# A change to a kernel

A Trainium2 kernel in raw Bass. Each change is traced through the code before it is run; then its result is given, and at the end why.

## The inputs

From the reference program:

~~~python
D_MODEL = 1024
BATCH = 1
SEQ = 256
DEPTH = 2
GRID_W = 64
CTX_LEN = 256
N_MIXERS = 2
N_RET_LAYERS = (DEPTH + 1) // 2
N_DIFF_LAYERS = DEPTH // 2
RET_HEADS = 4
RET_DK = D_MODEL // RET_HEADS
RET_DV = 2 * RET_DK
RET_CHUNK = 128
RET_IN = 2 * RET_HEADS * RET_DK + 3 * RET_HEADS * RET_DV
DIFF_HEADS = 8
DIFF_D = D_MODEL // (2 * DIFF_HEADS)
DIFF_Q_BLOCK = 128
FFN_HIDDEN = ((8 * D_MODEL // 3 + 127) // 128) * 128
CONV_W = 3
ROPE_BASE = 10000.0
EPS = 1e-6
DEPTH_2 = 1
HEAD_DIM = 64
N_HEADS_A = 8
N_HEADS_B = 8
D_A = N_HEADS_A * HEAD_DIM
D_B = N_HEADS_B * HEAD_DIM
N_IDX_HEADS = 8
IDX_DIM = 64
D_RNN = 512
N_RNN_BLOCKS = 8
RNN_BLOCK = D_RNN // N_RNN_BLOCKS
CONV_WIDTH = 4
LRU_C = 8.0
D_FF = 4 * D_MODEL
MOBA_BLOCK = 256
MOBA_TOPK = 3
DSA_MAX_TOPK = 256
Q_BLOCK = 128
N_BUCKETS = 32
MAX_DISTANCE = 128
N_BRANCHES = 3
N_ATTN_HEADS = N_HEADS_A + N_HEADS_B
NEG = -1e30
D_IN = sum(IN_SPLITS)
IN_OFFSETS = tuple(int(o) for o in np.cumsum(IN_SPLITS)[:-1])
def setup_inputs(seed=0):
    out = dict(first_inputs(seed))
    for name, value in second_inputs(seed + 1).items():
        if name != "x":
            out[name + "_2"] = value
    return out
def setup_inputs(seed=0):
    import zlib
    import numpy as np
    out = dict(_drawn_inputs(seed))
    spreads = {}
    factors = {'diff_lq1': 2.963,
     'diff_lk1': 4.29,
     'diff_lq2': 2.922,
     'diff_lk2': 3.953,
     'ffn_conv_b': 5.168,
     'b_r_2': 8.0,
     'b_i_2': 4.522}
    for name, (base, spread) in spreads.items():
        noise = np.random.default_rng([zlib.crc32(name.encode()), seed]).standard_normal(out[name].shape)
        drawn = base * np.exp(spread * noise) if base else spread * noise
        out[name] = __import__('jax').numpy.asarray(drawn.astype(out[name].dtype))
    for name, factor in factors.items():
        out[name] = (out[name] * factor).astype(out[name].dtype)
    return out
~~~

## The kernel

This version passes the check below. Parts that the changes do not touch are left out, as marked.

~~~python
import math
from contextlib import ExitStack
import numpy as np
import concourse.bass as bass
from concourse import mybir
ALU = mybir.AluOpType
ACT = mybir.ActivationFunctionType
AX = mybir.AxisListType
F32 = mybir.dt.float32
F32R = mybir.dt.float32r
BF16 = mybir.dt.bfloat16
P = 128
# ... lines 13 to 29 left out
SLOTS = 4
# ... lines 31 to 40 left out
    half = width // 2
# ... lines 42 to 143 left out
def build(nc, a, out):
    ctx = ExitStack()
    with ctx:
# ... lines 147 to 184 left out
        ps = ctx.enter_context(nc.psum_tensor("ps", [P, 8, 512], F32))
# ... lines 186 to 281 left out
        def score_base(i, h, t, heads_q, heads_v):
            return heads_q if (i, h, t) == (LAST, 0, 0) else heads_v + score_bank(i, h, t)
        LAST = DH // 2 - 1
# ... lines 285 to 318 left out
        vec_own = sem("vec_own")
# ... lines 320 to 340 left out
        rows_done, tile_done = sem("rows_done"), sem("tile_done")
# ... lines 342 to 348 left out
        half_done, y_squared = sem("half_done"), sem("y_squared")
# ... lines 350 to 370 left out
        dy_turned, dyt_hi, dyt_lo = sem("dy_turned"), sem("dyt_hi"), sem("dyt_lo")
# ... lines 372 to 508 left out
        def _(pe):
# ... lines 510 to 520 left out
            def units(fresh=False):
                s = S.next()
                for j in range(SLOTS):
# ... lines 524 to 526 left out
                    yield j
# ... lines 528 to 561 left out
            def step_down(bank0, tiles, first, last, late=True, kt=None, half=False, src=None, finish=False, apart=False):
# ... lines 563 to 566 left out
                for p, some in enumerate(passes):
# ... lines 568 to 570 left out
                    for j in range(SLOTS):
# ... lines 572 to 586 left out
                        elif j == SLOTS - 1:
                            mm.then_inc(rows_done, 1)
# ... lines 589 to 664 left out
            def dense_first(half):
                G.next()
                S.next()
                for j in range(SLOTS):
                    pe.wait_ge(lo_done, j + 1)
                    for z in range(2):
                        pe.wait_ge(part_low, 2 * j + z + 1 if j == 0 else 2 * j + 2)
                        for i in range(4):
# ... lines 673 to 681 left out
                            yield j, z, i
# ... lines 683 to 707 left out
            def dense_tokens(half):
                G.next()
                base = S.next() * SLOTS
                for j in range(SLOTS):
# ... lines 712 to 718 left out
                    yield j
            def dense_qk(half):
                G.next()
                base = S.next() * SLOTS
                for j in range(SLOTS):
# ... lines 724 to 728 left out
                    yield j
# ... lines 730 to 846 left out
            def project_rows(half, part):
                for s in range(RH):
                    x = A.next()
                    base = S.next() * SLOTS
                    for j in range(SLOTS):
# ... lines 852 to 860 left out
                        yield s, j
# ... lines 862 to 884 left out
            def dense_features(half, passes=((0, TOK),), fresh=0):
# ... lines 886 to 889 left out
                for x, (c, n) in enumerate(passes):
                    for j in range(SLOTS):
# ... lines 892 to 902 left out
                        yield SLOTS * x + j
# ... lines 904 to 945 left out
            def project_parts(x_half, c_half):
# ... lines 947 to 967 left out
                for tiles in ((0,), (1,), (2, 3)):
                    for j in range(SLOTS):
# ... lines 970 to 977 left out
                        elif j == SLOTS - 1:
                            mm.then_inc((tile_done, rows_done)[tiles[0]], 1)
                        yield tiles[0] // 2, j
# ... lines 981 to 987 left out
            heads_v = 4 - heads_q
# ... lines 989 to 998 left out
            def score(i, h, t):
# ... lines 1000 to 1012 left out
                b = score_base(i, h, t, heads_q, heads_v)
# ... lines 1014 to 1026 left out
                mm.then_inc(dprob_turned, 1)
            def values(i, heads=range(2)):
                pe.wait_ge(dpt_ready, 2 * i + heads[-1] + 1)
                pe.wait_ge(emptied, values_group[0])
                for h in heads:
                    for t in range(2):
                        for k in range(4):
                            mm = pe.matmul(ps[:, heads_v + value_bank(i, h), t * P:(t + 1) * P], dpt[:, h, k, t * P:(t + 1) * P],
                                           dvs[i % 2][:, k, h * P:(h + 1) * P], start=k == 0, stop=k == 3)
                    mm.then_inc(dvalued, 1)
            def turn_dy(i, heads=range(2)):
                pe.wait_ge(dy_ready, 2 * i + heads[-1] + 1)
                for h in heads:
                    for t in range(2):
                        mm = pe.transpose(ps[:, heads_v + turned_bank(i, h), h * SEQ + t * P:h * SEQ + (t + 1) * P], dy[:, h, t, :], ident[:, :])
                mm.then_inc(dy_turned, 1)
            values_group = [0]
            def project_qk(i):
                g = G.next()
                if i:
                    pe.wait_ge(dqkt_ready, 2 * i)
                    if i > 1:
                        pe.wait_ge(dpt_ready, 2 * i - 2)
                else:
                    pe.wait_ge(emptied, g - 2)
                    pe.wait_ge(part_read, 1)
                    pe.wait_ge(part_odd, 5 * SLOTS)
                base = S.next() * SLOTS
                passes = ((0, 1, 2, 3),) if i else ((0, 1), (2, 3))
                for x, tiles in enumerate(passes):
                    for j in range(SLOTS):
                        pe.wait_ge(lo_done, base + j + 1)
                        if not i:
                            pe.wait_ge(part_low, (4 + x) * SLOTS + j + 1)
                        unit_h, unit_l = (wh[:, j, :], wl[:, j, :]) if i else ahead_unit(j)
                        for k in range(2):
                            f = 2 * j + k
                            for t in tiles:
                                c = 0 if t < 2 else 256
# ... lines 1066 to 1071 stand in the diff
            def project_v(i):
                g = G.next()
                if i:
                    pe.wait_ge(dexp_done, 4 * i)
                else:
                    pe.wait_ge(emptied, g - 1)
                for j in units():
                    for k in range(2):
                        f = 2 * j + k
                        for t in range(4):
                            mm = three(ps[:, heads_v + t, 0:256],
                                       uh[:, f, t * P:(t + 1) * P], ul[:, f, t * P:(t + 1) * P],
                                       wh[:, j, k * 256:(k + 1) * 256], wl[:, j, k * 256:(k + 1) * 256],
                                       f == 0, f == KD - 1)
                    mm.then_inc(unit_used, 1)
                    yield j
                values_group[0] = g + 1
            def attend_early(p, j):
                if j == 0:
# ... lines 1091 to 1101 stand in the diff
                for c in range(2):
                    for j in units:
                        k = SLOTS + j
                        mm = three(ps[:, heads_q + 2 + c, :], ah8[:, k, P:2 * P], al8[:, k, P:2 * P],
                                   wh[:, j, c * 512:(c + 1) * 512], wl[:, j, c * 512:(c + 1) * 512], k == 0, k == KD - 1)
                        if c:
                            mm.then_inc(unit_used, 1)
                        elif j == units[-1]:
                            mm.then_inc(half_done, 1)
            def project_heads():
                G.next()
                pe.wait_ge(dqkt_ready, DH)
                pe.wait_ge(dexp_done, 4 * LAST + 1)
                for s in range(2):
                    base = S.next() * SLOTS
                    for half in (range(0, 2), range(2, 4)):
                        apart = s == 1 and half[0] == 2
                        for z in ((0,), (1,)) if apart else ((0, 1),):
                            if z == (1,):
                                heads_apart(half)
                                continue
                            for j in half:
                                pe.wait_ge(lo_done, base + j + 1)
                                k = 4 * s + j
                                pe.wait_ge(dyt_lo, LAST + 1 + k % 2 if apart else k // 2 + 1)
                                for t in z:
                                    for c in range(2):
                                        mm = three(ps[:, heads_q + 2 * t + c, :], ah8[:, k, t * P:(t + 1) * P], al8[:, k, t * P:(t + 1) * P],
                                                   wh[:, j, c * 512:(c + 1) * 512], wl[:, j, c * 512:(c + 1) * 512], k == 0, k == KD - 1)
                                    if t == 0 and not apart:
                                        yield k - 0.5
                                if 1 in z:
                                    mm.then_inc(unit_used, 1)
                                elif j == 3:
                                    mm.then_inc(rows_done, 1)
                                if not apart:
                                    yield k
            for i in range(DH // 2):
                for j in project_qk(i):
                    if i:
                        attend_early(i - 1, j)
                    elif j == 2:
                        pe.wait_ge(y_gated, 8)
                        turn_part(10, norm_b[1][2:4], heads_v)
# ... lines 1146 to 1155 left out
            for k in project_heads():
# ... lines 1157 to 1161 left out
                elif k == 2:
                    turn_dprob(LAST, 0, heads_v + 2)
                elif k == 3:
                    turn_dprob(LAST, 1, heads_v)
# ... lines 1166 to 1216 left out
                hb = open_group()
                for j in units():
                    for k in range(2):
                        for m in range(4):
                            f, o = 2 * j + k, k * 512 + m * P
                            mm = three(ps[:, hb + m, 0:SEQ], wh[:, j, o:o + P], wl[:, j, o:o + P], uh[:, f, 0:SEQ], ul[:, f, 0:SEQ],
                                       f == 0, f == KD - 1)
                    mm.then_inc(unit_used, 1)
                    if j == 0:
                        turn_tokens(half, kept)
            turn_normed(5, 8, 3)
            with pe.Fori(0, 5) as i:
                S.enter(i, 2)
                G.enter(i, 2)
                step_features(SEQ, fresh=True)
                step_features(SEQ)
            S.leave(5)
            G.leave(5)
            step_features(SEQ)
            project(2, 6, half=True, apart=True)
            turn_first()
            first_by_tiles(first_unit)
            def mix_step(kind, fresh=False):
                g = G.next()
                half = 4 * (g % 2)
                pe.wait_ge(emptied, g - 1)
                for j in units(fresh):
                    for k in range(2):
                        f = 2 * j + k
                        if kind == "f":
                            for m in range(4):
                                o = k * 512 + m * P
                                mm = three(ps[:, half + m, 0:SEQ], wh[:, j, o:o + P], wl[:, j, o:o + P],
                                           uh[:, f, 0:SEQ], ul[:, f, 0:SEQ], f == 0, f == KD - 1)
                        elif kind == "kw":
                            mm = three(ps[0:72, half, 0:SEQ], wh[:, j, k * 72:(k + 1) * 72], wl[:, j, k * 72:(k + 1) * 72],
                                       uh[:, f, 0:SEQ], ul[:, f, 0:SEQ], f == 0, f == KD - 1)
                        else:
# ... lines 1255 to 1260 stand in the diff
                pe.wait_ge(emptied, G.now() - 1)
            def head_rows(h):
                return slice(64 * (h % 2), 64 * (h % 2) + 64), h // 2
            def turn_wi(half):
                for t in range(2):
                    mm = pe.transpose(ps[:, half, t * 8:(t + 1) * 8], kwt[64:72, t * P:(t + 1) * P], ident[64:72, 64:72])
                mm.then_inc(wi_turned, 1)
            def index_scores(t, n, half):
                for h in range(8):
                    r, m = head_rows(h)
                    c = ((h % 2) * 4 + h // 2) * n
                    mm = pe.matmul(ps[:, half + c // 512, c % 512:c % 512 + n], qkt5[r, 4, m, t * P:(t + 1) * P],
                                   (kwt, kit)[h % 2][r, 0:n], start=True, stop=True)
                mm.then_inc(idx_scored, 1)
            def recurrent_gates(half):
                pe.wait_ge(mix_loaded, 64)
                pe.wait_ge(xcv_ready, 1)
                for z in range(2):
                    for b in range(8):
                        r, m = slice(64 * (b % 2), 64 * (b % 2) + 64), b // 2
                        mm = pe.matmul(ps[r, half + 2 * z + m // 2, (m % 2) * SEQ:(m % 2 + 1) * SEQ], wri[r, z, m, :],
                                       xcv[r, m, :], start=True, stop=True)
                mm.then_inc(rnn_summed, 1)
            def attend_scores(n, half):
                z, g = n // 2, n % 2
                for t, bank, n in ((1, 0, SEQ), (0, 2, P)):
                    for x in range(4):
                        r, m = head_rows(4 * g + x)
                        i = x // 2
                        mm = pe.matmul(ps[:, half + bank + x % 2, i * n:(i + 1) * n], qkt5[r, 2 * z, m, t * P:(t + 1) * P],
                                       qkt5[r, 2 * z + 1, m, 0:n], start=True, stop=True)
                mm.then_inc(mix_scored, 1)
            def turn_probabilities(n, half):
                pe.wait_ge(prob_ready, n + 1)
                e = lg[:, n % 2, :]
                for x in range(4):
                    o = (x % 2) * SEQ
                    pe.transpose(ps[:, half + x // 2, o:o + P], e[:, 1024 + x * P:1024 + (x + 1) * P], ident[:, :])
# ... lines 1299 to 1329 left out
                    other_emptied()
                    attend_scores(1, o)
                elif j == 2:
                    pe.wait_ge(mix_taken, 2)
                    turn_probabilities(0, o)
            pts_taken(1)
            for j, o in mix_step("kw"):
                if j == 1:
                    other_emptied()
                    attend_values(0, o + 3)
            pe.wait_ge(yab_lo, 1)
            for j, o in mix_step("f"):
                if j == 0:
                    other_emptied()
                    turn_wi(o)
                elif j == 1:
                    pe.wait_ge(wi_kept, 1)
                    turn_probabilities(1, o)
                elif j == 2:
                    attend_values(1, o + 3)
            pe.wait_ge(yab_lo, 2)
            for j, o in mix_step("f"):
                if j == 0:
                    other_emptied()
                    index_scores(1, SEQ, o)
                elif j == 2:
                    pe.wait_ge(idx_taken, 1)
                    index_scores(0, P, o)
            pe.wait_ge(idx_taken, 2)
            for _ in mix_step("f"):
                pass
            for _ in mix_step("t"):
                pass
            for j, o in mix_step("t"):
                if j == 0:
                    other_emptied()
                    attend_scores(2, o)
            pe.wait_ge(mix_taken, 3)
            for j, o in mix_step("t"):
# ... lines 1369 to 1375 stand in the diff
            for j, o in mix_step("t"):
                if j == 0:
                    other_emptied()
                    attend_values(2, o + 3)
                elif j == 2:
                    turn_probabilities(3, o)
            pts_taken(4)
            pe.wait_ge(yab_lo, 3)
            for j, o in mix_step("t"):
                if j == 0:
                    other_emptied()
                    attend_values(3, o + 3)
                elif j == 1:
                    pe.wait_ge(yab_lo, 4)
                    recurrent_gates(o)
            pe.wait_ge(rnn_taken, 1)
            for _ in mix_step("t"):
                pass
            for _ in mix_step("t"):
                pass
            def rows_by_tile(half, lh8, ll8, kt, first, last, done, apart=False):
                base = S.next() * SLOTS
                for t in range(2):
                    if t and apart:
                        tile_apart(half, lh8, ll8, kt)
                        continue
                    for j in range(SLOTS):
                        pe.wait_ge(lo_done, base + j + 1)
                        for c in range(2):
                            mm = three(ps[:, half + 2 * t + c, :], lh8[:, kt + j, t * P:(t + 1) * P], ll8[:, kt + j, t * P:(t + 1) * P],
                                       wh[:, j, c * 512:(c + 1) * 512], wl[:, j, c * 512:(c + 1) * 512],
                                       first and j == 0, last and j == SLOTS - 1)
                        if t:
                            mm.then_inc(unit_used, 1)
                        elif j == SLOTS - 1:
                            mm.then_inc(done, 1)
                        yield t, j
            def tile_apart(half, lh8, ll8, kt):
                for c in range(2):
# ... lines 1415 to 1447 left out
            for _ in rows_by_tile(half, ctx_h, ctx_l, 4, False, True, rows_done, apart=True):
# ... lines 1449 to 1460 left out
        def _(act):
# ... lines 1462 to 1466 left out
            def split(size=UNIT, late=None, n=0, units=range(SLOTS)):
                s = W.next() if units[-1] == SLOTS - 1 else W.now()
                if late:
                    A.next()
                for j in units:
                    act.wait_ge(raw_loaded[j], s * 32 + 32)
                    if not (isinstance(s, int) and s == 0):
                        act.wait_ge(unit_used, s * SLOTS + (j - SLOTS + 1))
                    T.mark(act.activation(wh[:, j, 0:size], raw[:, j, 0:size], ACT.Copy), hi_done)
                    if late:
                        T.mark(act.activation(ah[:, j, 0:n], late(j), ACT.Copy), ak_hi)
# ... lines 1478 to 1552 left out
            def norm_second():
                rms_parts[0] += 1
                for c in range(2):
# ... lines 1556 to 1559 left out
                    if c == 0:
                        yield
# ... lines 1562 to 1789 left out
            def rows_full(part):
                if part == 0:
                    projections[0] += 1
                    act.wait_ge(rows_done, projections[0] + 1)
                else:
                    act.wait_ge(unit_used, S.now() * SLOTS)
            def finish_rows():
# ... lines 1797 to 1799 left out
                T.mark(act.activation(junk[:, :], ps[:, hb:hb + 2, :], ACT.Square, scale=float(D) ** -0.5,
                                      accum_out=st[:, 0:1]), y_squared)
# ... lines 1802 to 1804 left out
                square_half(ps[:, hb + 2, :], 0, y_squared)
# ... lines 1806 to 1808 left out
                square_half(ps[:, hb + 3, :], 1, y_squared)
# ... lines 1810 to 1843 left out
            def finish_first(early):
# ... lines 1845 to 1848 left out
                T.mark(act.activation(junk[:, :], ps[:, hb:hb + 2, :], ACT.Square, scale=float(D) ** -0.5,
                                      accum_out=st[:, 0:1]), y_squared)
# ... lines 1851 to 1854 left out
                square_half(ps[:, hb + 2, :], 0, y_squared)
# ... lines 1856 to 1858 left out
                square_half(ps[:, hb + 3, :], 1, y_squared)
# ... lines 1860 to 1906 left out
            act.wait_ge(rows_done, 1)
# ... lines 1908 to 1934 left out
            heads_v = 4 - heads_q
# ... lines 1936 to 1938 left out
            def take_v(i):
                step_full()
                T.mark(act.activation(dvs[i % 2][:, 0:2, :], ps[:, heads_v:heads_v + 2, 0:256], ACT.Copy), act_evac)
            def take_turned(i):
                act.wait_ge(dqk_turned, i + 1)
                T.mark(act.activation(dqh, ps[:, heads_q, :].rearrange("p (h n) -> p h n", h=2), ACT.Copy, scale=DD ** -0.5), dqkt_high)
                for h in range(2):
                    T.mark(act.activation(dkh[:, h, :], ps[:, heads_q + 1 + h, :], ACT.Copy), dqkt_high)
            def exponents(i, h, t):
                b = score_base(i, h, t, heads_q, heads_v)
# ... lines 1949 to 1953 left out
            def take_dprob(i, h, b):
                act.wait_ge(dprob_turned, 2 * i + h + 1)
                T.mark(act.activation(dpt[:, h, :, :], ps[:, b:b + 2, :].rearrange("p b (k n) -> p (b k) n", k=2), ACT.Copy), dpt_ready)
            def square_values(i, heads=range(2)):
                for h in heads:
                    act.wait_ge(dvalued, 2 * i + h + 1)
                    for t in range(2):
                        o = 2 * h + t
                        T.settle()
                        T.mark(act.activation(junk[:, 0:P], ps[:, heads_v + value_bank(i, h), t * P:(t + 1) * P], ACT.Square,
# ... lines 1964 to 1974 left out
            def take_dy(i, heads=range(2)):
                act.wait_ge(dy_turned, i + heads[-1] + 1 if i == LAST else i + 1)
                k, o = 2 * i + heads[0], heads[0] * SEQ
                n = len(heads)
                T.mark(act.activation(ah8[:, k:k + n, :], ps[:, heads_v + turned_bank(i, heads[0]), o:o + n * SEQ].rearrange("p (h n) -> p h n", h=n), ACT.Copy,
                                      scale=lamt[:, 5:6]), dyt_hi)
            def attend_early(p, size):
                if p:
                    rms_values(p - 1)
                split(size, units=range(0, 1))
                exponents(p, 0, 0)
                if p:
                    take_dy(p - 1)
                exponents(p, 0, 1)
                split(size, units=range(1, 2))
                exponents(p, 1, 0)
                exponents(p, 1, 1)
                split(size, units=range(2, 4))
            for i in range(DH // 2):
                if i:
                    attend_early(i - 1, 512)
                take_qk()
                split(units=range(0, 2))
                take_turned(i)
                split(units=range(2, 3))
                if i:
                    for h in range(2):
                        take_dprob(i - 1, h, heads_q + 2 * h)
                if i == LAST:
                    take_v(i)
                split(units=range(3, 4))
                if i < LAST:
                    take_v(i)
            exponents(LAST, 0, 0)
            square_values(LAST - 1)
            root_values()
            exponents_next()
            exponents(LAST, 0, 1)
# ... lines 2013 to 2023 stand in the diff
                root_values(range(h, h + 1))
            for h in range(2):
                take_dy(LAST, range(h, h + 1))
            S.base += 2
            finish_rows()
            shift0[0] = 24
            prep()
            first = par.now()
            with act.Fori(0, 5) as i:
                for c, n in ((W, 2), (S, 2), (par, 2), (F, 2)):
                    c.enter(i, n)
                T.enter(i, {hi_done: 8, act_evac: 2, act_own: 2, ffn_lin: 2})
                split()
                read_ffn(i * 4, SEQ)
                split()
                read_ffn(i * 4 + 2, SEQ)
            for c in (W, S, par, F):
                c.leave(5)
            T.leave(5)
            split(units=range(0, 3))
            start_late(lambda j: hid2[:, j, :], SEQ, first + 2)
            split(units=range(3, 4))
            read_ffn(20, SEQ)
            project(lambda k: hid2[:, k, :], SEQ, par.now())
            roots_next()
            shift0[0] = None
            finish_first(lambda units: split_early(first_unit, S_MIX, units))
            par.next()
            Q.base += 4
            norms[0] += 1
            tile_highs(0)
            split(units=range(3, 4))
            for _ in norm_second():
                pass
            tile_highs(1)
            def read_half(dst):
                hb = step_full()
                T.mark(act.activation(dst[:, 0:2, :], ps[:, hb:hb + 2, 0:SEQ], ACT.Copy), act_evac)
# ... lines 2062 to 2069 left out
            def softmax(n, wide):
                e, c = lg[:, n % 2, :], 40 + 16 * (n % 2)
                if wide:
                    act.wait_ge(nmax_ready, n + 1)
                for x in range(4) if wide else range(4, 8):
                    c0, w = (x * SEQ, SEQ) if x < 4 else (1024 + (x - 4) * P, P)
                    T.mark(act.activation(e[:, c0:c0 + w], e[:, c0:c0 + w], ACT.Exp, bias=st[:, c + x:c + 1 + x],
                                          accum_out=st[:, c + 8 + x:c + 9 + x]), exp_done if x == 7 else act_own)
            def take_turned(n, half):
                act.wait_ge(prob_turned, n + 1)
                T.mark(act.activation(pts[:, 0:1024].rearrange("p (b n) -> p b n", b=2), ps[:, half:half + 2, :], ACT.Copy), pts_act)
# ... lines 2081 to 2085 left out
                T.mark(act.activation(dst, ps[:, half:half + banks, :].rearrange("p b (x n) -> p (b x) n", n=dst.shape[2]), ACT.Relu), idx_taken)
            def take_recurrent(z, half):
                dst, b0 = ((rt, BR0), (it, BI0))[z]
                act.wait_ge(rnn_summed, 1)
                for m in range(4):
                    T.mark(act.activation(dst[:, m, :], ps[:, half + 2 * z + m // 2, (m % 2) * SEQ:(m % 2 + 1) * SEQ],
                                          ACT.Sigmoid, bias=gcol[:, b0 + m:b0 + m + 1]), rnn_taken if (z, m) == (1, 3) else act_own)
            def take_merged(t, half):
                act.wait_ge(mg_turned, t + 1)
                T.mark(act.activation(uh[:, :, SEQ + t * P:SEQ + (t + 1) * P],
                                      ps[:, half + 2 * t:half + 2 * t + 2, :].rearrange("p b (x n) -> p (b x) n", x=4), ACT.Copy, scale=0.5), mg_hi)
            def parts(*order):
                for u in order:
                    split(units=range(u, u + 1))
            mix0 = par.base
            even, odd = 4 * (mix0 % 2), 4 - 4 * (mix0 % 2)
            split()
            read_values(vab[:, 0, :])
            split()
            read_half(qkt5[:, 0])
            split()
            read_half(qkt5[:, 1])
            parts(0, 1)
            softmax(0, True)
            parts(2)
            hb = step_full()
            T.mark(act.activation(xcp, ps[:, hb:hb + 4, 0:SEQ], ACT.Copy), act_evac)
            softmax(0, False)
            parts(3)
            split(144, units=range(0, 1))
            T.settle()
            for m in range(4):
                T.mark(act.activation(xcv[:, m, :], xcp[:, m, :], ACT.Identity,
                                      scale=gcol[:, CW0 + 12 + m:CW0 + 13 + m], bias=gcol[:, CB0 + m:CB0 + m + 1]),
                       xc_lin if m == 3 else act_own)
            split(144, units=range(1, 3))
            take_turned(0, odd)
            softmax(1, True)
            read_half(qkt5[:, 4])
# ... lines 2125 to 2134 stand in the diff
            parts(2)
            take_values(1, odd + 3)
            hb = step_full()
            T.mark(act.activation(gy, ps[:, hb:hb + 4, 0:SEQ], ACT.Gelu_apprx_tanh), act_evac)
            parts(3)
            parts(0)
            take_index(1, rl, 4, even)
            parts(1, 2)
            take_index(0, rl0, 2, even)
            read_half(qkt5[:, 2])
            parts(3)
            parts(0, 1, 2)
            read_half(qkt5[:, 3])
            parts(3)
            parts(0, 1, 2)
            read_values(vab[:, 2, :])
            parts(3)
            parts(0, 1, 2)
            read_gate(0)
            parts(3)
            parts(0)
            softmax(2, True)
            softmax(2, False)
            parts(1, 2)
            take_turned(2, even)
            read_gate(1)
            parts(3)
            parts(0)
            softmax(3, True)
            softmax(3, False)
            take_values(2, odd + 3)
            parts(1, 2)
            take_turned(3, odd)
            read_gate(2)
            parts(3)
            parts(0)
            take_values(3, even + 3)
            parts(1)
            take_recurrent(0, even)
            parts(2)
            take_recurrent(1, even)
# ... lines 2176 to 2267 left out
        def _(vec):
# ... lines 2269 to 2271 left out
            def split(size=UNIT, late=None, n=0, units=range(SLOTS)):
                s = W.next() if units[-1] == SLOTS - 1 else W.now()
                x = A.next() if late else None
                for j in units:
                    vec.wait_ge(hi_done, s * SLOTS + (j + 1))
                    T.mark(vec.tensor_tensor(wl[:, j, 0:size], raw[:, j, 0:size], wh[:, j, 0:size], ALU.subtract), lo_done)
                    if late:
                        vec.wait_ge(ak_hi, x * SLOTS + (j + 1))
                        T.mark(vec.tensor_tensor(al[:, j, 0:n], late(j), ah[:, j, 0:n], ALU.subtract), ak_lo)
# ... lines 2281 to 2619 left out
                gate(4 * h + 1, main)
                ahead(range(2, 3))
            step_full()
            close()
            split_rows(0, 0, range(3, 4))
            split_rows(0, 1, range(0, 1))
            gate(4 * RH - 2, side)
            split_rows(0, 1, range(1, 3))
            gate(4 * RH - 1, side)
            split_rows(0, 1, range(3, 4))
            split_rows(0, 2, range(0, 2))
            take_y(2 * RH - 2, side)
            split_rows(0, 2, range(2, 3))
            take_y(2 * RH - 1, side)
            split_rows(0, 2, range(3, 4))
            T.settle()
            vec.wait_ge(yt_act, 2 * RH)
            split_rows(0, 3, range(4))
            F = Count()
            gates = [0, 0]
            def project(source, n, nt, gate_dmas):
                T.settle()
                split(512, lambda j: source(4 + j // 2), n)
                with vec.Fori(0, 3) as i:
                    W.enter(i, 1)
                    A.enter(i, 1)
                    T.enter(i, {lo_done: 4, ak_lo: 4})
                    split(UNIT, lambda j: source(i * 4 + (6 + j)), n)
                W.leave(3)
                A.leave(3)
                T.leave(3)
                take_gates(nt, gate_dmas)
                split(UNIT, lambda j: source(18 + j), n)
                S.base += 6
            def take_gates(nt, dmas):
                if gates[0] == 0:
                    vec.wait_ge(residual_loaded, 32)
                gates[0] += 16 * dmas
                vec.wait_ge(gate_loaded, gates[0])
# ... lines 2659 to 2667 stand in the diff
                                         gb[:, 0, o].rearrange("p (c n) -> p c n", c=n), ALU.mult), done)
            def add_gated(t, parts):
                act_read()
                T.settle()
                own(vec.reciprocal(st[:, 8 + t:9 + t], st[:, 4 + t:5 + t]))
                for o in parts:
                    T.mark(vec.scalar_tensor_tensor(out=res[:, t, o], in0=ytmp[:, t, o], scalar=st[:, 8 + t:9 + t],
                                                    in1=res[:, t, o], op0=ALU.mult, op1=ALU.add), h_ready)
            def finish_rows(gain0, scale0):
                half = 4 * (par.next() % 2)
                gate_y(half, 0, whole[0], vec_own)
                add_gated(0, whole)
                gate_y(half + 2, 1, parted[0], vec_own)
                norm_rows(0, whole)
                gate_y(half + 3, 1, parted[1], emptied)
                add_gated(1, parted)
                row_scales(gain0, scale0)
                split(units=range(0, 1))
                norm_rows(1, parted)
            def split_early(unit, units):
                for j in units:
                    vec.wait_ge(hi_done, W.now() * SLOTS + (j + 1))
                    h, l = unit(j)
                    T.mark(vec.tensor_tensor(l, raw[:, j, :], h, ALU.subtract), lo_done)
            def tile_lows(t):
                cols = slice(t * P, (t + 1) * P)
                T.settle()
                for b in range(2):
                    highs[0] += 1
                    vec.wait_ge(u_high, highs[0])
                    T.mark(vec.tensor_tensor(ul[:, 4 * b:4 * b + 4, cols], normed[:, 4 * b:4 * b + 4, cols], uh[:, 4 * b:4 * b + 4, cols], ALU.subtract), u_low)
            def apply_tile(t, hb):
                cols = slice(t * P, (t + 1) * P)
                for b in range(2):
                    if (t, b) != (0, 0):
                        vec.wait_ge(turned, Q.next() + 1)
                    T.mark(vec.tensor_tensor(normed[:, 4 * b:4 * b + 4, cols], ps[:, hb + 2 * t + b, :].rearrange("p (f n) -> p f n", f=4),
                                             acol[:, 0, 4 * b:4 * b + 4].unsqueeze(2).to_broadcast([P, 4, P]), ALU.mult), u_half)
                tile_lows(t)
# ... lines 2707 to 2866 left out
            heads_v = 4 - heads_q
# ... lines 2868 to 2884 left out
            def take_turned(i):
                vec.wait_ge(dqkt_high, 3 * i + 1)
                T.mark(vec.scalar_tensor_tensor(out=dql, in0=ps[:, heads_q, :].rearrange("p (h n) -> p h n", h=2), scalar=DD ** -0.5,
                                                in1=dqh, op0=ALU.mult, op1=ALU.subtract), vec_own)
                for h in range(2):
                    vec.wait_ge(dqkt_high, 3 * i + 2 + h)
                    T.mark(vec.tensor_tensor(dkl[:, h, :], ps[:, heads_q + 1 + h, :], dkh[:, h, :], ALU.subtract), dqkt_ready)
            def take_v(i):
                step_full()
                T.mark(vec.tensor_copy(dvs[i % 2][:, 2:4, :], ps[:, heads_v + 2:heads_v + 4, 0:256]), vec_own)
                close()
            def row_maxima(i, h, t):
                b, o = score_base(i, h, t, heads_q, heads_v), 40 + 4 * h + 2 * t
# ... lines 2898 to 2909 left out
            def scale_values(i, heads=range(2)):
# ... lines 2911 to 2914 left out
                for h in heads:
                    for t in range(2):
                        o = 2 * h + t
                        T.mark(vec.tensor_scalar(dy[:, h, t, :], ps[:, heads_v + value_bank(i, h), t * P:(t + 1) * P],
                                                 shares(i, 2 * o),
                                                 st[:, 24 + o:25 + o], ALU.mult, ALU.mult), (vec_own, dy_ready)[t])
            def take_dy(i, heads=range(2)):
# ... lines 2922 to 2924 left out
                T.mark(vec.scalar_tensor_tensor(out=al8[:, k:k + n, :], in0=ps[:, heads_v + turned_bank(i, heads[0]), o:o + n * SEQ].rearrange("p (h n) -> p h n", h=n),
# ... lines 2926 to 2943 left out
            for i in range(DH // 2):
# ... lines 2945 to 2948 left out
                take_turned(i)
# ... lines 2950 to 3056 left out
            def take_turned(n, half):
                vec.wait_ge(prob_turned, n + 1)
                T.mark(vec.tensor_copy(pts[:, 1024:1536], ps[:, half + 2, :]), pts_vec)
# ... lines 3060 to 3072 left out
                own(vec.scalar_tensor_tensor(out=wk[:, t, 0:n], in0=wk[:, t, 0:n], scalar=float(8 * HD) ** -0.5,
                                             in1=causal[:, t, 0:n], op0=ALU.mult, op1=ALU.add))
            def convolve(*taps):
                vec.wait_ge(xc_lin, 1)
                for d in taps:
                    T.settle()
                    for m in range(4):
                        c = CW0 + 4 * (3 - d) + m
                        T.mark(vec.scalar_tensor_tensor(out=xcv[:, m, d:SEQ], in0=xcp[:, m, 0:SEQ - d], scalar=gcol[:, c:c + 1],
                                                        in1=xcv[:, m, d:SEQ], op0=ALU.mult, op1=ALU.add),
                               xcv_ready if (d, m) == (3, 3) else vec_own)
            def take_step():
                step_full()
                close()
            def parts(*order):
                for u in order:
                    split(units=range(u, u + 1))
            mix0 = par.base
            even, odd = 4 * (mix0 % 2), 4 - 4 * (mix0 % 2)
            split()
            read_values(vab[:, 1, :])
            split()
            read_half(qkt5[:, 0])
            parts(0, 1, 2)
            read_half(qkt5[:, 1])
            parts(3)
            parts(0)
            biased(0, even)
            maxima(0)
            parts(1, 2)
            take_step()
            parts(3)
            split(144, units=range(0, 1))
            biased(1, odd)
            normalise(0)
            maxima(1)
            split(144, units=range(1, 3))
            take_turned(0, odd)
            read_half(qkt5[:, 4])
# ... lines 3112 to 3127 stand in the diff
            take_values(1, odd + 3)
            convolve(2, 3)
            take_step()
            parts(3)
            parts(0, 1)
            weigh(1, SEQ, rl)
            parts(2)
            weigh(0, P, rl0)
            read_half(qkt5[:, 2])
            parts(3)
            parts(0, 1)
            choose(TOPK // 16)
            parts(2)
            read_half(qkt5[:, 3])
            parts(3)
            parts(0, 1)
            choose(TOPK // 32)
            read_values(vab[:, 3, :])
            parts(2, 3)
            choose(TOPK // 16 - TOPK // 32, True)
            parts(0)
            biased(2, odd)
            parts(1)
            maxima(2)
            take_step()
            parts(2)
            parts(3)
            parts(0)
# ... lines 3156 to 3163 stand in the diff
            parts(3)
            parts(0)
            normalise(3)
            take_values(2, odd + 3)
            parts(1, 2)
            take_turned(3, odd)
            take_step()
            parts(3)
            parts(0)
            take_values(3, even + 3)
            parts(1, 2)
            take_step()
            parts(3)
            parts(0)
            vec.wait_ge(rnn_taken, 1)
            for m in range(4):
                T.mark(vec.tensor_scalar(rt[:, m, :], rt[:, m, :], lgt[:, 4, 8 + m:9 + m], -8.0, ALU.mult, ALU.mult),
                       lru_arg if m == 3 else vec_own)
            T.mark(vec.tensor_tensor(it, it, xcv, ALU.mult), vec_own)
            parts(1, 2)
            take_step()
            parts(3)
            vec.wait_ge(lru_fun, 1)
            own(vec.tensor_tensor(rt, la, la, ALU.mult))
            T.mark(vec.scalar_tensor_tensor(out=lt, in0=rt, scalar=1.0, in1=lt, op0=ALU.add, op1=ALU.mult), lru_sq)
            parts(0, 1, 2)
            take_step()
            parts(3)
            vec.wait_ge(lru_root, 1)
            T.settle()
            own(vec.tensor_tensor(it, it, lt, ALU.mult))
            for m in range(4):
                if m == 2:
                    parts(0)
                T.mark(vec.tensor_tensor_scan(out=xcv[:, m, :], data0=la[:, m, :], data1=it[:, m, :], initial=0.0,
                                              op0=ALU.mult, op1=ALU.add), vec_own)
            T.settle()
            T.mark(vec.tensor_tensor(gy, gy, xcv, ALU.mult), yc_ready)
            parts(1)
# ... lines 3203 to 3254 left out
            vec.wait_ge(rows_done, 4)
# ... lines 3256 to 3315 left out
            vec.wait_ge(rows_done, 5)
# ... lines 3317 to 3428 left out
~~~

## The check

Each version is built for the chip and then run in the instruction-level simulator with its race detector on. The run must end, and the outputs must be finite and agree with the reference within bounds. A version can fail by a data race, a semaphore race, a deadlock, NaN or inf, wrong values, a read of memory that it has not written, or a refusal by the build. The simulator fills memory that was never written with NaN and refuses most reads of bytes that still belong to an earlier tile.

## Change 1, to the kernel above

~~~diff
--- before.py
+++ after.py
@@ -1066,6 +1066,8 @@
                                 mm = three(ps[:, heads_q + t, c:512], uh[:, f, t * P:(t + 1) * P], ul[:, f, t * P:(t + 1) * P],
                                            unit_h[:, k * 512 + c:(k + 1) * 512], unit_l[:, k * 512 + c:(k + 1) * 512],
                                            f == 0, f == KD - 1)
+                            if k == 0:
+                                yield SLOTS * x + j - 0.5
                         if x == len(passes) - 1:
                             mm.then_inc(unit_used, 1)
                         yield SLOTS * x + j
@@ -1091,11 +1093,11 @@
                     if p:
                         values(p - 1)
                     score(p, 0, 0)
-                elif j == 1:
+                elif j == 1.5:
                     score(p, 0, 1)
                     if p:
                         turn_dy(p - 1)
-                elif j == 2:
+                elif j == 2.5:
                     score(p, 1, 0)
                     score(p, 1, 1)
             def heads_apart(units):
@@ -1255,6 +1257,8 @@
                             for t in range(2):
                                 mm = three(ps[:, half + t, :], uh[:, f, t * P:(t + 1) * P], ul[:, f, t * P:(t + 1) * P],
                                            wh[:, j, k * 512:(k + 1) * 512], wl[:, j, k * 512:(k + 1) * 512], f == 0, f == KD - 1)
+                        if k == 0:
+                            yield j - 0.5, 4 - half
                     mm.then_inc(unit_used, 1)
                     yield j, 4 - half
             def other_emptied():
@@ -1369,7 +1373,7 @@
                 if j == 0:
                     other_emptied()
                     attend_scores(3, o)
-                elif j == 3:
+                elif j == 2.5:
                     pe.wait_ge(mix_taken, 4)
                     turn_probabilities(2, o)
             pts_taken(3)
@@ -2013,11 +2017,11 @@
             take_dy(LAST - 1)
             exponents(LAST, 1, 0)
             exponents(LAST, 1, 1)
+            take_dprob(LAST, 0, heads_v + 2)
+            split(units=range(0, 2))
+            take_dprob(LAST, 1, heads_v)
+            split(units=range(2, 3))
             roots_next()
-            split(units=range(0, 2))
-            take_dprob(LAST, 0, heads_v + 2)
-            split(units=range(2, 3))
-            take_dprob(LAST, 1, heads_v)
             split(units=range(3, 4))
             for h in range(2):
                 square_values(LAST, range(h, h + 1))
@@ -2125,10 +2129,10 @@
             split(144, units=range(3, 4))
             parts(0, 1)
             take_values(0, even + 3)
-            softmax(1, False)
-            parts(2)
             hb = step_full()
             T.mark(act.activation(kwt[0:72, :], ps[0:72, hb, 0:SEQ], ACT.Copy), act_evac)
+            parts(2)
+            softmax(1, False)
             parts(3)
             parts(0, 1)
             take_turned(1, odd)
@@ -2659,9 +2663,14 @@
                 for k in range(nt // 2):
                     T.mark(vec.tensor_tensor(gb[:, k, :], gb[:, k, :], gn, ALU.mult), vec_own)
             squared = [0]
+            first_rows = [1]
             def gate_y(b, t, o, done):
                 squared[0] += 1
-                vec.wait_ge(y_squared, squared[0])
+                if t == 0:
+                    first_rows[0] += 1
+                    vec.wait_ge(rows_done, first_rows[0])
+                else:
+                    vec.wait_ge(y_squared, squared[0])
                 n = (o.stop - o.start) // 512
                 T.settle()
                 T.mark(vec.tensor_tensor(ytmp[:, t, o].rearrange("p (c n) -> p c n", c=n), ps[:, b:b + n, :],
@@ -3112,16 +3121,16 @@
             split(144, units=range(3, 4))
             parts(0)
             take_values(0, even + 3)
-            parts(1, 2)
+            parts(1)
             hb = step_full()
             act_read()
             T.mark(vec.tensor_copy(kit[64:128, :], ps[0:64, hb, 0:SEQ]), emptied)
+            parts(2)
             normalise(1)
-            parts(3)
-            parts(0)
             vec.wait_ge(wi_turned, 1)
             T.mark(vec.tensor_copy(wiw, ps[:, odd, 0:16].rearrange("p (t h) -> p t h", t=2)), wi_kept)
-            parts(1)
+            parts(3)
+            parts(0, 1)
             take_turned(1, odd)
             convolve(1)
             parts(2)
@@ -3156,8 +3165,8 @@
             biased(3, even)
             normalise(2)
             parts(1)
+            take_turned(2, even)
             masked(3)
-            take_turned(2, even)
             maxima(3, False)
             parts(2)
             take_step()
~~~

### Trace

1. The diff, hunk by hunk.
- `project_qk`: an extra yield after k == 0 of each unit, numbered `SLOTS * x + j - 0.5`.
- `attend_early` on PE: `score(p, 0, 1)` and `turn_dy` move from j == 1 to 1.5, and the head 1 scores from 2 to 2.5.
- `mix_step`: an extra yield `j - 0.5` for every kind.
- `turn_probabilities(2, o)` moves from j == 3 to 2.5.
- ACT tail of the heads: both `take_dprob(LAST, ...)` move ahead of splits, and `roots_next()` comes after them.
- ACT mix: the `kwt` copy comes before `parts(2)`, and `softmax(1, False)` after it.
- `gate_y`: for t == 0 the wait is on `rows_done` (2, 3, ...) instead of `y_squared`.
- VEC mix: the `kit` copy and the `wi_turned` wait move relative to the splits.
- VEC mix: `take_turned(2, even)` goes ahead of `masked(3)`.

2. Do the new yields disturb other consumers? With i == 0, `project_qk` yields -0.5, 0, 0.5, 1, 1.5, 2, ... up to 7. The branch `elif j == 2` matches once, as before. In `mix_step` the values are -0.5, 0, ..., 2.5, 3, and consumers compare with 0, 1, 2 and 2.5 only. `mm` is a local of the generator, and `mm.then_inc(unit_used, 1)` attaches to the k == 1 matmul. The count of `unit_used` stays four per step.

3. Is there a cycle from scores issued half a unit later? At 1.5 PE needs `lo_done` for unit 2 of qk(i), and at 2.5 for unit 3. ACT runs one step ahead: in iteration i - 1 the full-size splits of units 0:2, 2:3 and 3:4 after `take_qk()` are those of qk(i). The size-512 splits inside `attend_early(i - 1, 512)` belong to v(i). So ACT splits v unit 0 after qk unit 0 is used, takes `exponents(p, 0, 0)` from the score at j == 0, then waits for the score at 1.5. It owes PE no high part for qk units 2 and 3 by then. Its `units=range(1, 2)` needs qk unit 1 used, which has passed at 1.5. `units=range(2, 4)` follows the 2.5 scores and gates only v(i). The ACT side has no cycle; the matching VEC lines are left out.

4. Do mid-unit scores spoil accumulation? qk accumulates in `heads_q + t`, t = 0..3. For p < LAST, the interleaved scores and turned dy use `heads_v + ...`. The PSUM page of the Trainium skill has `first_mm` clear bits only in the bank it writes, so open groups in the other half keep theirs.

5. `turn_probabilities(2, o)` at 2.5 comes after k == 0 of unit 3, so it needs the same `lo_done` as j == 3 did. `mix_taken` 4 comes from `biased(3, even)` and the ready count 3 from `normalise(2)`. Both precede VEC `parts(1)` and `take_turned(2, even)`. ACT needs `parts(1, 2)` first; its unit 2 waits for unit 2 of the current step, used before 2.5. VEC's `take_turned` reads bank even + 2 while ACT reads even and even + 1, so the banks are disjoint. `masked(3)` has no role in making those bytes.

6. ACT tail. `take_dprob(LAST, 0, heads_v + 2)` waits for a transpose PE issues at k == 2 of `project_heads`. The s = 0 units were split inside the loop, so PE reaches k == 2 and k == 3 without the postponed splits, which serve s = 1. Could VEC sit at one of those s = 1 splits before making the probabilities? VEC's order there is left out and cannot be settled. The printed part shows no cycle.

7. Mix, around kw. ACT: `take_values(0, even + 3)`, `step_full()`, `kwt` copy, `parts(2)`, `softmax(1, False)`, `parts(3)`. VEC: `take_values`, `parts(1)`, `act_read()`, `kit` copy marking `emptied`, `parts(2)`, `normalise(1)`, `wi_turned`, `parts(3)`. The `kwt` copy waits for the kw step, whose four units are split by `split(144, units=range(3, 4))`. VEC `parts(2)` needs ACT `parts(2)`, which needs kw unit 2 used. `normalise(1)` needs the softmax, which depends on nothing VEC does later. `turn_wi(o)` is issued at j == 0 of the following "f" step: it needs that step's unit 0, already split, `yab_lo` 1 from `take_values(0)`, and `emptied` from the `kit` copy. So `wi_turned` arrives without unit 3. At j == 1 PE waits for `wi_kept` and `prob_ready` 2, both marked before VEC's `parts(3)`. The order closes.

8. `gate_y` counts. Is `first_rows = [1]` right? ACT waits `rows_done` at `projections[0] + 1`, that is 2 for the first such projection and 3 for the second. `project_heads` adds one at s == 1, j == 3, z == (0,). Later VEC waits of 4 and 5 fit three increments before the mix output. VEC's 2 and 3 therefore name tile 0 of the right projection. `squared[0]` still advances for t == 0, so later waits on `y_squared` keep their numbers. The data is complete when VEC reads it.

9. `gate_y`, the other side. Which engine else touches those banks? ACT's `finish_rows` issues `act.activation(junk[:, :], ps[:, hb:hb + 2, :], ACT.Square, ...)` marked `y_squared`, after the same `rows_done`. VEC issues `tensor_tensor` with input `ps[:, b:b + n, :]`, where b = half and n = 2: the same two banks, all 128 partitions. Before the change VEC waited for `y_squared` 1, hence for the square's end. Now both wait only for `rows_done` 2. `T.settle()` is called by VEC for its own marks; its printed uses pair it with VEC's earlier results. `act_read()` comes only afterwards, in `add_gated`.

10. Is read against read harmless? Bytes are not altered, and `ytmp`, `junk` and `st` are separate. But the PSUM page of the Trainium skill says two different engines on one bank and quadrant at once raise a collision, ScalarE read with VectorE read included, with wrong data to the readers. Each access covers 1024 columns per partition, roughly a microsecond, and both are released by one increment. No edge orders them in either direction. VEC's product needs no output of the square, so no hidden data dependence restores the order. The `kit` copy, by contrast, still has `act_read()` between ACT's and VEC's reads of one bank.

11. The same happens in `finish_first`, whose ACT square also reads `hb:hb + 2`, if its left-out VEC side calls `gate_y` with t == 0. The t == 1 halves keep `y_squared`.

12. Weighing. The yield shifts and mix reorderings close on the printed lines; the ACT tail leaves a small deadlock risk in unseen VEC lines. The unordered ACT and VEC reads of banks half and half + 1 in `finish_rows` follow from printed lines on every schedule. The forecast is a PSUM bank conflict there. The remaining doubt is whether the detector counts two reads as a conflict.

Verdict before the run: it fails with a data race (chance of passing: 30 in 100).

### Result

The version failed with a data race.

~~~text
PsumBankConflict: PSUM bank conflict (core 0): DVE READ(ps) and the earlier Activation READ(ps) both use PSUM bank 4, partitions 0-31, and nothing orders them: the earlier instruction is Activation instruction #589 and engine DVE is only synchronized with Activation instructions through #588.
Prior Instruction I-11163 : ACT Activation wait:S[dyt_hi]>=5 out=[dt.bfloat16@junk_set:[[1024, 128], [1, 1024]], dt.float32@st_set:[[80, 128], [1, 1]]] in=[dt.float32@ps_set+2048:[[4096, 128], [1, 1024]], 0, 0.03125, 0] func=ActivationFunctionType.Square  update:S[y_squared]++1
Current Instruction I-14135 : DVE TensorTensor wait:S[vec_own]>=341 out=[dt.float32@arena_set+15360:[[20224, 128], [1, 1024]]] in=[dt.float32@ps_set+2048:[[4096, 128], [1, 1024]], dt.float32@arena_set+11264:[[20224, 128], [1, 1024]]] op=AluOpType.mult  update:S[vec_own]++1
~~~

## Trying a fix

Steps 9 and 10 found this. The message's DVE TensorTensor is `gate_y` at t == 0; Activation #589 is the square marked `y_squared`. Offset 2048 is bank 4. DVE must wait for that square; restoring the `y_squared` wait in the shared `gate_y` also covers any t == 0 call in `finish_first`.

~~~diff
--- before.py
+++ after.py
@@ -2664,12 +2664,7 @@
                     T.mark(vec.tensor_tensor(gb[:, k, :], gb[:, k, :], gn, ALU.mult), vec_own)
             squared = [0]
-            first_rows = [1]
             def gate_y(b, t, o, done):
                 squared[0] += 1
-                if t == 0:
-                    first_rows[0] += 1
-                    vec.wait_ge(rows_done, first_rows[0])
-                else:
-                    vec.wait_ge(y_squared, squared[0])
+                vec.wait_ge(y_squared, squared[0])
                 n = (o.stop - o.start) // 512
                 T.settle()
~~~

The counter `squared[0]` already advances on every call, so the restored wait names the square of the same tile and half, and the two engines read banks 4 and 5 in turn. ACT's square needs only `rows_done` and earlier work, so the edge should close no cycle. What remains is a fault hidden behind this one: the moved `take_dprob` against left-out VEC lines, or the reordered mix steps. Most of those orders close on printed lines. Chance of passing: 80 in 100.

The patched version passed the check.

The run confirms that waiting for `y_squared` orders the two reads, and that the rest of change 1 passes in the simulator; the patched version was not run on a chip. The patch cures the fault and adds no order beyond the original wait. It gives up the overlap of VEC's tile 0 product with ACT's square. `finish_first` is mended too if its left-out VEC side calls `gate_y`. No hunk was tested alone.

## Why change 1 failed

The deciding rule is in the PSUM page of the Trainium skill: two engines must not be in one bank and quadrant at the same time, reads against reads included. Before the change, the `y_squared` wait kept them apart, since the increment fires when the square completes. A chip is exposed too: the page measures this pair as a collision, with status 1004 and mostly wrong data for the readers.

The trace in hindsight. The forecast was right. Steps 9 and 10 decided it, and both hold. The result settles the doubt in step 12, whether two reads count: they do. It also confirms the width of 1024 columns, which step 9 took from the unprinted `whole[0]`.

Step 3 (VEC side), step 6 (VEC order) and step 11 (VEC side of `finish_first`) rest on left-out lines. The patched version keeps the moved `take_dprob` calls and passes, so step 6's deadlock risk did not occur in the simulator.

To carry over. When a wait on another engine's PSUM access is dropped or moved to the producer's semaphore, check whether the two engines' accesses share a bank and quadrant and whether any other edge still orders them. The rule covers writes as well as reads, and accesses in different banks or quadrants need no such edge. Complete data does not make two reads safe together.
